# A change to a kernel

A Trainium2 kernel in raw Bass. Each change is traced through the code before it is run; then its result is given, and at the end why.

## The inputs

From the reference program:

~~~python
D_MODEL = 1024
BATCH = 1
SEQ = 256
DEPTH = 2
HEAD_DIM = 64
QBLOCK = 128
ROPE_THETA = 10000.0
PLE_DIM = 256
LN_EPS = 1e-5
RMS_EPS = 1e-6
NEG = -1e30
BIG = 1e30
A_HEADS = 8
IDX_HEADS = 8
IDX_DIM = 64
DSA_TOPK_MAX = 256
B_HEADS = 8
CMP_LEN = 32
CMP_STRIDE = 16
SEL_LEN = 32
SEL_BLOCKS_MAX = 8
WINDOW = 512
C_HEADS = 16
FORGET_BIAS_INIT = 3.0
N_EXPERTS = 64
TOP_K = 8
N_GROUPS = 8
TOPK_GROUPS = 4
D_EXPERT = 256
ROUTED_SCALE = 2.5
EXPERT_BLOCK = 256
N_EVEN = (DEPTH + 1) // 2
N_ODD = DEPTH // 2
ALPHA = (2.0 * DEPTH) ** 0.25
BETA = (8.0 * DEPTH) ** -0.25
MIX_A = A_HEADS * HEAD_DIM
MIX_B = B_HEADS * HEAD_DIM
MIX_EVEN = MIX_A + MIX_B
MIX_ODD = C_HEADS * HEAD_DIM
EVEN_SPLITS = (MIX_A, HEAD_DIM, HEAD_DIM, IDX_HEADS * IDX_DIM, IDX_DIM, IDX_HEADS, MIX_B, 6 * HEAD_DIM, 3 * B_HEADS)
EVEN_COLS = sum(EVEN_SPLITS)
ODD_SPLITS = (MIX_ODD, MIX_ODD, MIX_ODD, C_HEADS)
ODD_COLS = sum(ODD_SPLITS)
kernel_name = 'hybrid_dsa_nsa_fox_moe_trunk'
~~~

The reference program's inputs, by name, type and shape:

~~~text
x: float32 [1, 256, 1024]
p: float32 [2, 1, 256, 256]
ev_w_in: float32 [1, 1024, 2144]
ev_b_gate: float32 [1, 24]
ev_cmp_pos_k: float32 [1, 32, 64]
ev_cmp_w1_k: float32 [1, 2048, 64]
ev_cmp_w2_k: float32 [1, 64, 64]
ev_cmp_pos_v: float32 [1, 32, 64]
ev_cmp_w1_v: float32 [1, 2048, 64]
ev_cmp_w2_v: float32 [1, 64, 64]
ev_w_o: float32 [1, 1024, 1024]
od_w_in: float32 [1, 1024, 3088]
od_b_f: float32 [1, 16]
od_w_o: float32 [1, 1024, 1024]
ln1_g: float32 [2, 1024]
ln1_b: float32 [2, 1024]
ln2_g: float32 [2, 1024]
ln2_b: float32 [2, 1024]
router_w: float32 [2, 1024, 64]
router_bias: float32 [2, 64]
exp_w1: float32 [2, 64, 1024, 256]
exp_w3: float32 [2, 64, 1024, 256]
exp_w2: float32 [2, 64, 256, 1024]
sh_w1: float32 [2, 1024, 256]
sh_w3: float32 [2, 1024, 256]
sh_w2: float32 [2, 256, 1024]
ple_w_gate: float32 [2, 1024, 1024]
ple_w_proj: float32 [2, 256, 1024]
ple_norm_g: float32 [2, 1024]
~~~

## The kernel

This version passes the check below. Parts that the changes do not touch are left out, as marked.

~~~python
from contextlib import ExitStack
import numpy as np
import concourse.bass as bass
from concourse import mybir
ALU = mybir.AluOpType
ACT = mybir.ActivationFunctionType
F32 = mybir.dt.float32
F32R = mybir.dt.float32r
BF16 = mybir.dt.bfloat16
AX_X = mybir.AxisListType.X
P = 128
D = 1024
DC = D // P
# ... lines 14 to 16 left out
HD = 64
# ... lines 18 to 28 left out
CMP_LEN = 32
CMP_STRIDE = 16
N_CMP = (SEQ - CMP_LEN) // CMP_STRIDE + 1
CMP_PAD = 16
NE = 64
# ... lines 34 to 41 left out
ODD_COLS = 3 * D + FOX_HEADS
SLOTS = 64
PAIRS = NE // 2
OCTETS = NE // 8
OSLOT = 8 * SLOTS
TILE_SLOTS = SLOTS // NT
RING = 4
SLOT = 6144
PIECE = 512
UNROLL = 4
# ... lines 52 to 65 left out
def constant_table():
# ... lines 67 to 76 left out
    last = np.arange(N_CMP) * CMP_STRIDE + CMP_LEN - 1
    for c in range(NT):
# ... lines 79 to 81 left out
        ok[:, :N_CMP] = last[None, :] <= (c * P + r)[:, None]
        t[:, C_CBIAS + CMP_PAD * c:C_CBIAS + CMP_PAD * (c + 1)] = np.where(ok, 0.0, NEG)
        t[:, C_CVALID + CMP_PAD * c:C_CVALID + CMP_PAD * (c + 1)] = ok
    t[:N_CMP, C_CCOS:C_CCOS + 32] = cos[last]
    t[:N_CMP, C_CSIN:C_CSIN + 32] = sin[last]
# ... lines 87 to 95 left out
def build_trunk(nc, a, out):
    with ExitStack() as ctx:
# ... lines 98 to 100 left out
        def sem(name):
            if name not in sems:
                sems[name] = ctx.enter_context(nc.semaphore(name))
            return sems[name]
        ps = ctx.enter_context(nc.psum_tensor("ps", [P, 8, 512], F32))
        ring = sb("ring", RING, SLOT)
        const = sb("const", C_END)
        x_tok = sb("x_tok", NT, D)
# ... lines 109 to 114 left out
        y_hi = nc.alloc_sbuf_tensor_at("y_hi", [P, D], F32R, offset=qkT_at)
        y_lo = nc.alloc_sbuf_tensor_at("y_lo", [P, D], F32R, offset=qkT_at + 4 * D)
        x_lo = nc.alloc_sbuf_tensor_at("x_lo", [P, NT, D], F32R, offset=qkT_at + 8 * D)
# ... lines 118 to 124 left out
        x_hi = nc.alloc_sbuf_tensor_at("x_hi", [P, NT, D], F32R, offset=xT_at)
        gates_bf = nc.alloc_sbuf_tensor_at("gates_bf", [P, NT, 3, NE], BF16, offset=proj_at + 4 * DC * OSLOT)
        ident_bf = ctx.enter_context(nc.sbuf_tensor("ident_bf", [P, P], BF16))[:, :]
        causal_bf = ctx.enter_context(nc.sbuf_tensor("causal_bf", [P, P], BF16))[:, :]
        o_tok = sb("o_tok", NT, D)
        gb_row = sb("gb_row", 2, D)
        router_w = sb("router_w", DC, NE)
        router_b = sb("router_b", NE)
# ... lines 133 to 138 left out
        gates = sb("gates", NT, NE)
# ... lines 140 to 154 left out
        v_fox = proj[:, :, :].rearrange("p t n -> p (t n)")[:, 0:NT * D].rearrange("p (t n) -> p t n", t=NT)
# ... lines 156 to 158 left out
        aug_q = proj_flat[:, NT * D:NT * D + 8 * SEQ].rearrange("p (h n) -> p h n", h=8)
# ... lines 160 to 171 left out
        gate_rest = rows[:, 136:136 + NT * NE].rearrange("p (t e) -> p t e", t=NT)
# ... lines 173 to 202 left out
        def static_item(parts, release):
            items.append((parts, release))
        def piece(w, c0, c1):
            n = c1 - c0
            return ((0, DC * n), (DC, n), w.rearrange("(p c) n -> p c n", c=DC)[:, :, c0:c1])
        def piece_by_head(w, c0, c1):
            n = c1 - c0
            return ((0, DC * n), (DC, n), w.rearrange("(c p) n -> p c n", c=DC)[:, :, c0:c1])
        proj_pieces = {
            0: [(512, 1024), (1024, 1536), (1536, 2048), (2048, EVEN_COLS), (0, 512)],
            1: [(3 * D, ODD_COLS)] + [(c, c + PIECE) for c in range(0, 3 * D, PIECE)],
        }
        first_item = {}
        shared_item = {}
        for L in range(DEPTH):
            w_in = a["ev_w_in"][0] if L % 2 == 0 else a["od_w_in"][0]
            w_o = a["ev_w_o"][0] if L % 2 == 0 else a["od_w_o"][0]
            first_item[L] = len(items)
            for n, (c0, c1) in enumerate(proj_pieces[L % 2]):
                static_item([piece(w_in, c0, c1)], ("proj_mm", L, n))
            for n in range(2):
                static_item([piece_by_head(w_o, n * PIECE, (n + 1) * PIECE)], ("wo_mm", L, n))
            shared_item[L] = len(items)
            items.append(("shared", ("shared_down", L, 0)))
            for e in range(NE):
                items.append(("expert", ("exp_down", L, e)))
            static_item([((0, 2 * D), (2, D), a["ple_w_proj"][L].rearrange("(p c) n -> p c n", c=2))], ("ple_mm", L, 0))
            for n in range(2):
                static_item([piece(a["ple_w_gate"][L], n * PIECE, (n + 1) * PIECE)], ("ple_mm", L, 1 + n))
        def release_value(rel):
            what, L, n = rel
            if what == "proj_mm":
                return sem(f"proj_mm{L}"), NT * (n + 1)
            if what == "wo_mm":
                return sem(f"wo_mm{L}"), 2 * (NT - 1) + n + 1
            if what == "shared_down":
                return sem("shared_down"), NT * (L + 1)
# ... lines 240 to 253 stand in the diff
        w1_loaded = [sem(f"w1_loaded{s}") for s in range(RING)]
        def slot_view(k, n, c):
            return ring[:, k % RING, 0:c * n].rearrange("p (c n) -> p c n", c=c)
        def wait_item(eng, k):
# ... lines 258 to 264 stand in the diff
            w1 = ring[:, slot, 0:UP_N].rearrange("p (c f) -> p c f", c=DC)
            w3 = ring[:, slot, UP_N:2 * UP_N].rearrange("p (c f) -> p c f", c=DC)
            w2 = ring[:, slot, DOWN0:DOWN0 + 2 * D].rearrange("p (c n) -> p c n", c=2)
            return w1, w3, w2
        def by_f(h, t):
            return h.rearrange("p (f n) -> p f n", f=2)[:, :, t * P:(t + 1) * P]
        QKT_BATCHES = [((5, 6, 7, 8), 0), ((9,), 2), ((10, 11, 12, 13), 0), ((4,), 2), ((14, 15), 3), ((0, 1, 2, 3), 5)]
        def proj_bank(j, t):
            return 6 + t if j == 4 else 4 + (2 * j + t) % 4
        def rope_views(t, src, n, dst):
            to = o_tok if src == QA else roped
            if src == KS:
                return (proj[:, t, KS:KS + 4 * HD].rearrange("p (n q h k) -> p n q h k", n=2, q=2, h=2)[:, :, 0],
                        roped[:, t, dst * HD:(dst + 4) * HD].rearrange("p (n q h k) -> p n q h k", n=2, q=2, h=2)[:, :, 0],
                        const[:, C_COS + 32 * t:C_COS + 32 * t + 32], const[:, C_SIN + 32 * t:C_SIN + 32 * t + 32])
            return (proj[:, t, src:src + n * HD].rearrange("p (n h k) -> p n h k", n=n, h=2),
                    to[:, t, dst * HD:(dst + n) * HD].rearrange("p (n h k) -> p n h k", n=n, h=2),
                    const[:, C_COS + 32 * t:C_COS + 32 * t + 32], const[:, C_SIN + 32 * t:C_SIN + 32 * t + 32])
        def rope(eng, step, src, dst, cs, sn, tmp, rows_=P):
            n = src.shape[1]
            c = cs.unsqueeze(1).unsqueeze(1)
            s = sn.unsqueeze(1).to_broadcast([rows_, n, 32])
            tmp = tmp[0:rows_, 0:n * 32].rearrange("p (n k) -> p n k", n=n)
            step(eng.tensor_tensor(tmp, src[:, :, 1, :], s, ALU.mult))
            step(eng.tensor_tensor(dst, src, c.to_broadcast([rows_, n, 2, 32]), ALU.mult))
            step(eng.tensor_tensor(dst[:, :, 0, :], dst[:, :, 0, :], tmp, ALU.subtract))
            step(eng.tensor_tensor(tmp, src[:, :, 0, :], s, ALU.mult))
            return eng.tensor_tensor(dst[:, :, 1, :], dst[:, :, 1, :], tmp, ALU.add)
        UNITS = {0: [(what, t, g) for what, t in (("sel", 0), ("win", 0), ("sel", 1), ("dsa", 0), ("win", 1), ("dsa", 1))
                     for g in range(2)],
                 1: [("fox", t, g) for t in range(NT) for g in range(4)]}
        FIRST_UNIT = (0, len(UNITS[0]))
        OUTS = {0: [(7, 0, 3, 4), (6, 0, 7, 0), (7, 1, 9, 4), (6, 1, 11, 0)],
                1: [(6, 0, 1, 0), (7, 0, 3, 4), (6, 1, 5, 0), (7, 1, 7, 4)]}
        CMP_STEP = (6, 12)
        FIRST_SCORES = (1, 2)
        def out_bank(what, g):
            return (6 if g < 2 else 7) if what == "fox" else (6 if what == "dsa" else 7)
        BRANCH = {"sel": (20, 28, VS), "win": (20, 30, VW), "dsa": (0, 8, VA)}
        def n_keys(t):
            return (t + 1) * P
        def unit_slots(g):
            return [4 * g + 2 * j + parity for parity in range(2) for j in range(2)]
        @block.sync
        def _(sp):
            rows_of = "(p c) f -> p (c f)"
            def up_load(slot, w1, w3):
                gate_load(slot, w1)
                lin_load(slot, w3)
            def gate_load(slot, w1):
                sp.dma_start(ring[:, slot, 0:UP_N], w1.rearrange(rows_of, c=DC)).then_inc(w1_loaded[slot], 16)
            def lin_load(slot, w3):
                sp.dma_start(ring[:, slot, UP_N:2 * UP_N], w3.rearrange(rows_of, c=DC)).then_inc(w_loaded[slot], 16)
            def down_load(slot, w2):
                sp.dma_start(ring[:, slot, DOWN0:DOWN0 + 2 * D], w2.rearrange(rows_of, c=2)).then_inc(down_loaded[slot], 16)
            def ffn_load(slot, w1, w3, w2):
                up_load(slot, w1, w3)
                down_load(slot, w2)
            def over_load(L, e):
                up = rows_of
                done = sem(f"over_loaded{L}")
                sp.dma_start(ring[:, 0, 0:UP_N], a["exp_w1"][L, e].rearrange(up, c=DC)).then_inc(done, 16)
                sp.dma_start(ring[:, 0, UP_N:2 * UP_N], a["exp_w3"][L, e].rearrange(up, c=DC)).then_inc(done, 16)
                sp.dma_start(ring[:, 0, DOWN0:DOWN0 + 2 * D], a["exp_w2"][L, e].rearrange(up, c=2)).then_inc(done, 16)
            sp.dma_start(x_tok[:, 0, :], a["x"][0, 0:P, :]).then_inc(sem("x_loaded0"), 16)
            sp.dma_start(ident, a["const"][:, C_ID:C_ID + P]).then_inc(sem("ident_loaded"), 16)
            for L in range(DEPTH):
                k = first_item[L]
                e0 = shared_item[L] + 1
                end = e0 + NE + 3
                while k < end:
# ... lines 336 to 354 stand in the diff
                        with sp.If(flag > 0):
                            sp.wait_ge(sem("exp_down"), (L + 1) * PAIRS)
                            over_load(L, 0)
                            with sp.Fori(1, NE) as e:
                                sp.wait_ge(sem(f"over_added{L}"), e)
                                over_load(L, e)
                            sp.wait_ge(sem(f"over_added{L}"), NE)
                        continue
                    if k >= RING:
                        sp.wait_ge(*release_value(items[k - RING][1]))
                    parts = items[k][0]
                    if parts == "shared":
                        ffn_load(k % RING, a["sh_w1"][L], a["sh_w3"][L], a["sh_w2"][L])
                    elif parts == "expert":
                        e = k - e0
                        ffn_load(k % RING, a["exp_w1"][L, e], a["exp_w3"][L, e], a["exp_w2"][L, e])
                    elif k == 0:
                        (_, (c, n), src), = parts
                        for c0 in (0, 2):
                            sp.dma_start(slot_view(k, n, c)[:, c0:c0 + 2, :], src[:, c0:c0 + 2, :]).then_inc(sem(f"first_rows{c0}"), 16)
                        sp.dma_start(x_tok[:, 1, :], a["x"][0, P:SEQ, :]).then_inc(sem("x_loaded1"), 16)
                        sp.dma_start(slot_view(k, n, c)[:, DC // 2:DC, :], src[:, DC // 2:DC, :]).then_inc(w_loaded[0], 16)
                    else:
                        for (lo, hi), (c, n), src in parts:
                            sp.dma_start(slot_view(k, n, c), src).then_inc(w_loaded[k % RING], 16)
                    if k == 0:
                        sp.dma_start(const[:, P:C_END], a["const"][:, P:C_END]).then_inc(sem("const_loaded"), 16)
                    k += 1
            for t in range(NT):
                for half in range(2):
                    sp.wait_ge(sem(f"ple_out{DEPTH - 1}"), 2 * t + half + 1)
                    cols = slice(half * PIECE, (half + 1) * PIECE)
                    sp.dma_start(out[0, t * P:(t + 1) * P, cols], x_tok[:, t, cols]).then_inc(sem("out_stored"), 16)
            sp.wait_ge(sem("out_stored"), 32 * NT)
        @block.gpsimd
        def _(pool):
            pool.memset(small[:, 0:1024], 0.0).then_inc(sem("small_zero"), 1)
            pool.wait_ge(w_loaded[1], loaded[1])
# ... lines 393 to 418 left out
                pool.dma_start(gb_row[:, 1, :], a[b][L].partition_broadcast(P)).then_inc(sem("gb_loaded"), 16)
            load_layer(0)
            steps = [0]
            def step(ins):
                steps[0] += 1
                ins.then_inc(sem("pool_step"), 1)
                pool.wait_ge(sem("pool_step"), steps[0])
            pool.wait_ge(sem("const_loaded"), 16)
            for n, (src, heads, dst) in enumerate(((KA, 1, 8), (QB, 8, 20), (KS, 2, 28), (QA, 8, 0))):
                if src == QA:
                    pool.wait_ge(sem("cmp_h"), 1)
                for t in range(NT):
                    pool.wait_ge(sem(f"proj_t{t}_0"), (1, 3, 4, 5)[n])
                    ins = rope(pool, step, *rope_views(t, src, heads, dst), rope_tmp[:, :])
                    if t < NT - 1:
                        step(ins)
                ins.then_inc(sem("roped"), 1)
                pool.wait_ge(sem("roped"), n + 1)
            for L in range(DEPTH):
                if L:
                    load_layer(L)
                for v, (what, t, g) in enumerate(UNITS[L % 2]):
                    K = n_keys(t)
                    pool.wait_ge(sem("sc_coef"), FIRST_UNIT[L] + v + 1)
                    part = scores[:, v % 4, 0:4 * K].rearrange("p (s k) -> p s k", s=4)
                    pool.tensor_tensor(part, part, coef[:, v % 4, :].unsqueeze(2).to_broadcast([P, 4, K]), ALU.mult)\
                        .then_inc(sem("sc_scaled"), 1)
                for t in range(NT):
                    pool.wait_ge(sem("ln1_out"), NT * L + t + 1)
                    lo = x_lo[:, t, :].rearrange("p (c n) -> p n c", c=DC)
                    x_t = x_tok[:, t, :].rearrange("p (n c) -> p n c", c=DC)
                    step(pool.tensor_copy(lo, x_t))
                    step(pool.tensor_tensor(lo, x_t, lo, ALU.subtract))
                pool.memset(sel_bf[:, :, :], 0.0).then_inc(sem("sel_bf_zero"), 1)
                pool.wait_ge(sem("shared_up"), NT * (L + 1))
                for t in range(NT):
                    pool.tensor_copy(x_hi[:, t, :].rearrange("p (c n) -> p n c", c=DC),
                                     x_tok[:, t, :].rearrange("p (n c) -> p n c", c=DC)).then_inc(sem("x_split"), 1)
# ... lines 457 to 462 stand in the diff
        def _(pe):
            def transpose_tile(src, t):
                for c in range(DC):
                    ins = pe.transpose(ps[:, 2 * t + c // 4, (c % 4) * P:(c % 4 + 1) * P],
                                       src[:, t, c::DC], ident)
                    if t == 0 and c == DC // 2 - 1:
                        ins.then_inc(sem("xT_tp_half"), 1)
                ins.then_inc(sem("xT_tp"), 1)
            def wait_chunk(j, t, c):
                if c == 0 and t == 0:
                    pe.wait_ge(sem("xT_half"), j + 1)
                elif c == (DC // 2 if t == 0 else 0):
                    wait_tile("xT", j, t)
            def wait_tile(name, j, t):
                pe.wait_ge(sem(name + "_act"), NT * j + t + 1)
                if t > 0:
                    pe.wait_ge(sem(name + "_dve"), (NT - 1) * j + t)
            def unit_scores(L, u):
                what, t, g = UNITS[L % 2][u]
                K = n_keys(t)
                if u >= 2:
                    pe.wait_ge(sem("sc_exp"), FIRST_UNIT[L] + u - 1)
                for j in range(2):
                    heads = [(unit_slots(g)[2 * half + j], slice(HD * half, HD * half + HD),
                              ps[:, 2 * (u % 2) + half, j * K:(j + 1) * K]) for half in range(2)]
                    for h, r, o in heads:
                        q0, k0, _ = BRANCH.get(what, (0, 2 * 8 + 2 * (h // 2), None))
                        ins = pe.matmul(o, qkT[r, (q0 + h) // 2 if what != "fox" else h // 2, t * P:(t + 1) * P],
                                        qkT[r, k0 // 2, 0:K], start=j == 0, stop=False, skip_group_check=True)
                    if what == "fox":
                        for h, r, o in heads:
                            ins = pe.matmul(o, aug_q[r, h // 2, t * P:(t + 1) * P], aug_k[r, 0:K],
                                            start=False, stop=False, skip_group_check=True)
                if u == 0 and L == 0:
                    pe.wait_ge(sem("causal_cast"), 1)
                if what == "dsa":
                    pe.wait_ge(sem("selected"), t + 1)
# ... lines 500 to 592 left out
            def wo(L, t, n, chunks):
                k = shared_item[L] - 2 + n
                if t == 0 and 0 in chunks:
                    wait_item(pe, k)
                w = slot_view(k, PIECE, DC)
# ... lines 598 to 602 left out
            for L in range(DEPTH):
                if L % 2 == 0:
# ... lines 605 to 607 left out
                    def project_first():
                        c0, c1 = proj_pieces[0][0]
                        w = slot_view(0, c1 - c0, DC)
                        def chunks(t, first, last):
                            for c in range(first, last):
# ... lines 613 to 633 left out
                    def index_scores(batch):
                        if batch == 0:
                            pe.wait_ge(sem("qkT_copied"), 2)
                        for n in range(4 * batch, 4 * batch + 4):
                            t, h = n // HEADS, n % HEADS
                            r = slice(HD * (h % 2), HD * (h % 2) + HD)
# ... lines 640 to 651 left out
                    def compressed_hidden(part):
                        if part == 0:
                            pe.wait_ge(sem("cmp_blk"), 1)
                        for l in range(8 * part, 8 * part + 8):
                            for half in range(2):
                                r = slice(HD * half, HD * half + HD)
# ... lines 658 to 723 left out
                else:
# ... lines 725 to 727 left out
                    for t in range(NT):
# ... lines 729 to 737 left out
                        w = slot_view(kq, PIECE, DC)
# ... lines 739 to 748 left out
                    for j in range(1, 4):
                        k = first_item[L] + 1 + j
                        wait_item(pe, k)
                        w = slot_view(k, PIECE, DC)
# ... lines 753 to 766 left out
                    for j in range(2):
                        k = first_item[L] + 5 + j
                        wait_item(pe, k)
                        w = slot_view(k, PIECE, DC)
                        for t in range(NT):
                            last = j == 1 and t == NT - 1
                            if last:
# ... lines 774 to 776 left out
                            for c in range(DC):
                                if last and c % 4 == 0:
# ... lines 779 to 785 left out
                ks = shared_item[L]
# ... lines 787 to 804 left out
                def down_all(slot, tiles=range(NT)):
                    _, _, w2 = ffn_views(slot)
                    for t in tiles:
                        for half in range(2):
                            for f in range(2):
                                ins = pe.matmul(ps[:, 2 * t + half, :], h_all[:, f * SEQ + t * P:f * SEQ + (t + 1) * P],
                                                w2[:, f, half * PIECE:(half + 1) * PIECE], start=(f == 0), stop=(f == 1))
                    return ins
                def router(t, L=L):
# ... lines 814 to 816 left out
                    for c in range(DC):
                        ins = pe.matmul(ps[:, 6 + t, 0:NE], xT[:, c, t * P:(t + 1) * P], router_w[:, c, :],
# ... lines 819 to 824 left out
                wait_item(pe, ks)
                wait_tile("xT", 3 * L + 1, 0)
                up_tile(ks % RING, 0, between).then_inc(sem("shared_up"), 1)
                wait_tile("xT", 3 * L + 1, 1)
                router(1)
                up_tile(ks % RING, 1, None).then_inc(sem("shared_up"), 1)
                pe.wait_ge(sem("shared_h"), NT * L + 1)
                down_all(ks % RING, [0]).then_inc(sem("shared_down"), 1)
                pe.wait_ge(sem("router_dve"), NT * (L + 1))
                for t in range(NT):
                    ins = pe.matmul(ps[:, 6 + t, 0:NE], const[:, C_TRI:C_TRI + P], chosen[:, t, :], start=True, stop=True)
                ins.then_inc(sem("place_mm"), 1)
                pe.wait_ge(sem("shared_h"), NT * L + 2)
                down_all(ks % RING, [1]).then_inc(sem("shared_down"), 1)
                M0 = L * PAIRS
                O0 = L * OCTETS
                def gather(o, j, bank=0, halves=(0, 1)):
                    if j == 0:
                        pe.wait_ge(sem("sel_built"), o + (O0 + 1))
                    for c in halves:
                        by_tile = ps[:, bank + c, :].rearrange("p (e t s) -> p e t s", e=8, t=NT)
                        for t in range(NT):
                            for part in (x_hi, x_lo):
                                ins = pe.matmul(by_tile[:, :, t, :], part[:, t, (2 * j + c) * P:(2 * j + c + 1) * P],
                                                sel[:, t, :].rearrange("p (e s) -> p e s", e=8),
                                                start=(part is x_hi), stop=(part is x_lo), skip_group_check=True)
                    if 1 in halves:
                        ins.then_inc(sem("gathered"), 1)
                def sel_transpose(m, o, u, first=False):
                    if u == 0:
                        pe.wait_ge(sem("sel_bf_built"), o + (O0 + 1))
                    if not first:
                        pe.wait_ge(sem("hT_copied"), m + M0)
                    own = slice(u * P, u * P + P)
                    for t in range(NT):
                        pe.transpose(ps[:, 3, t * HD:(t + 1) * HD].bitcast(BF16), sel_bf[:, t, own], ident_bf)
                    for t in range(NT):
                        cols = slice(2 * m, 2 * m + 2) if isinstance(m, int) else bass.ds(2 * m, 2)
                        ins = pe.matmul(ps[:, 3, SEQ:SEQ + 6], sel_bf[:, t, own], gates_bf[:, t, :, cols],
                                        start=(t == 0), stop=(t == NT - 1))
                    ins.then_inc(sem("selT_tp"), 1)
                def exp_up(m, o, odd, u, par, first):
                    if not first:
                        pe.wait_ge(sem("exp_h"), m + M0)
                    views = [ffn_views((ks + 1 + 2 * par + b) % RING) for b in range(2)]
                    for w in range(2):
# ... lines 871 to 877 stand in the diff
                            if u == 0 and w == 0 and c % 2 == 0:
                                pe.wait_ge(sem("xe_copied"), 4 * o + (4 * O0 + c // 2 + 1))
                            for b in range(2):
                                ins = pe.matmul(ps[b * SLOTS:(b + 1) * SLOTS, 2, w * FE:(w + 1) * FE],
                                                xe(odd, c)[:, u * P + b * SLOTS:u * P + (b + 1) * SLOTS],
                                                views[b][w][:, c, :],
                                                start=(c == 0), stop=(c == DC - 1))
                        ins.then_inc(sem("exp_gate") if w == 0 else sem("exp_up"), 1)
                def h_transpose(m):
                    pe.wait_ge(sem("exp_h"), m + (M0 + 1))
                    pe.wait_ge(sem("selT_copied"), m + (M0 + 1))
                    for f in range(2):
                        ins = pe.transpose(ps[:, 3, f * P:(f + 1) * P], h_exp[:, f::2], ident)
                    ins.then_inc(sem("hT_tp"), 1)
# ... lines 892 to 903 stand in the diff
                                                hT[:, f, b * SLOTS:(b + 1) * SLOTS],
                                                views[b][:, f, half * PIECE:(half + 1) * PIECE], start=(f == 0), stop=(f == 1))
                        if by_half and half == 0:
                            ins.then_inc(sem("down_half"), 1)
                    ins.then_inc(sem("exp_down"), 1)
                def scatter(m, t, par, first, bank=6):
                    if t == 0:
                        pe.wait_ge(sem("y_split"), m + (M0 + 1))
                    if bank == 0:
                        pe.wait_ge(sem("y_added"), 2 * m + 2 * M0)
                    elif not (first and t == 0):
                        pe.wait_ge(sem("y_added"), 2 * m + (2 * M0 + t))
                    for half in range(2):
                        for part in (y_hi, y_lo):
                            ins = pe.matmul(ps[:, bank + half, :], selT[:, par, t * P:(t + 1) * P],
                                            part[:, half * PIECE:(half + 1) * PIECE],
                                            start=(part is y_hi), stop=(part is y_lo))
                    ins.then_inc(sem("scattered"), 1)
                def pe_step(m, o, odd, u, gather_next=True, selT_next=True, scatter_last=True, first=False):
                    par = u % 2
                    exp_up(m, o, odd, u, par, first and M0 == 0)
                    if scatter_last:
                        scatter(m - 1, 0, 1 - par, M0 == 0 and isinstance(m, int) and m == 1)
                    if gather_next:
                        pe.wait_ge(sem("xe_copied"), 4 * o + (4 * O0 + 4 + u))
                        gather(o + 1, u, halves=(0, 1) if scatter_last else (0,))
                    h_transpose(m)
                    if gather_next and not scatter_last:
                        gather(o + 1, u, halves=(1,))
                    if scatter_last:
                        scatter(m - 1, 1, 1 - par, False, bank=6 if gather_next else 0)
                    if selT_next:
                        sel_transpose(m + 1, o + 1 if u == 3 else o, (u + 1) % 4)
                    exp_down(m, par, first and M0 == 0, by_half=not selT_next)
                pe.wait_ge(sem("x_split"), NT * (L + 1))
                gather(0, 0, bank=4)
                pe.wait_ge(sem("shared_added"), NT * L + 1)
                gather(0, 1, bank=0)
# ... lines 942 to 960 left out
                for u in range(4):
                    if u == 1:
                        pe.wait_ge(sem("pT_done"), L + 1)
                    pe_step(PAIRS - 4 + u, OCTETS - 1, False, u, gather_next=False, selT_next=u < 3)
                pe.wait_ge(sem("over_flag"), L + 1)
                flag = pe.value_load(over_int[0:1, 0:1], min_val=0, max_val=1)
                pe.wait_ge(sem("y_added"), 2 * (M0 + PAIRS - 1))
                for half in range(2):
                    if half == 0:
                        pe.wait_ge(sem("y_split_half"), L + 1)
                    else:
                        pe.wait_ge(sem("y_split"), M0 + PAIRS)
                    for t, bank in ((0, 6), (1, 2)):
                        for part in (y_hi, y_lo):
                            ins = pe.matmul(ps[:, bank + half, :], selT[:, 1, t * P:(t + 1) * P],
                                            part[:, half * PIECE:(half + 1) * PIECE],
                                            start=(part is y_hi), stop=(part is y_lo))
                        ins.then_inc(sem("scattered_half") if half == 0 else sem("scattered"), 1)
                with pe.If(flag > 0):
                    pe.wait_ge(sem("y_added"), 2 * (M0 + PAIRS))
# ... lines 981 to 986 left out
                    with pe.Fori(0, NE) as e:
# ... lines 988 to 991 left out
                    pe.wait_ge(sem(f"over_added{L}"), NE)
                kp = ks + 1 + NE
                pe.wait_ge(sem("pT_done"), L + 1)
                wait_item(pe, kp)
                w = slot_view(kp, D, 2)
                for t in range(NT):
                    if t == 1:
                        pe.wait_ge(sem("y_added"), 2 * (M0 + PAIRS) - 1)
                    for half in range(2):
                        for c in range(2):
                            ins = pe.matmul(ps[:, 4 + 2 * t + half, :], ple_pT[:, c, t * P:(t + 1) * P],
                                            w[:, c, half * PIECE:(half + 1) * PIECE], start=(c == 0), stop=(c == 1))
# ... lines 1004 to 1006 left out
                for t in range(NT):
                    for n in range(2):
# ... lines 1009 to 1013 left out
                        w = slot_view(kp + 1 + n, PIECE, DC)
# ... lines 1015 to 1021 left out
        def _(act):
# ... lines 1023 to 1032 left out
            def attention(L):
                units = UNITS[L % 2]
                U, B = len(units), FIRST_UNIT[L]
                for u in range(U + 4):
# ... lines 1037 to 1058 left out
                    for n, (bank, t, last, c0) in enumerate(OUTS[L]):
                        if n % 2 == 0 and u == last + 4:
                            act.wait_ge(sem("pv_mm"), B + last + 1)
# ... lines 1062 to 1076 left out
            for L in range(DEPTH):
# ... lines 1078 to 1080 left out
                if L % 2 == 0:
# ... lines 1082 to 1097 left out
                    def duplicate(name, need, src):
                        act.wait_ge(sem(name), need)
                        if src == 28:
                            two = roped[:, :, src * HD:(src + 4) * HD].rearrange("p t (n q d) -> p t n q d", n=2, q=2)
                            act.activation(two[:, :, :, 1], two[:, :, :, 0], ACT.Copy).then_inc(sem("dup"), 1)
# ... lines 1103 to 1128 left out
                else:
# ... lines 1130 to 1139 left out
                    for j in range(2):
                        act.wait_ge(sem(f"proj_mm{L}"), NT + 8 + 2 * j + 1)
                        act.activation(v_fox[:, 0, j * PIECE:(j + 1) * PIECE], ps[:, 4 + 2 * j, :], ACT.Copy)\
# ... lines 1143 to 1151 left out
                for t in range(NT):
                    act.wait_ge(sem("router_mm"), NT * L + t + 1)
                    act.activation(sig[:, t, :], ps[:, 6 + t, 0:NE], ACT.Exp, scale=-1.0).then_inc(sem("router_e"), 1)
# ... lines 1155 to 1162 left out
                M0 = L * PAIRS
                def later(m, n):
                    return M0 > 0 or not isinstance(m, int) or m >= n
                O0 = L * OCTETS
                def xe_copy(o, odd, j, bank=0):
                    act.wait_ge(sem("gathered"), 4 * o + (4 * O0 + j + 1))
                    if j == 0 and later(o, 2):
                        act.wait_ge(sem("exp_up"), 4 * o + (M0 - 4))
                    act.activation(xe_two(odd, 2 * j), ps[:, bank:bank + 2, :], ACT.Copy).then_inc(sem("xe_copied"), 1)
                def silu(m):
                    act.wait_ge(sem("exp_up"), m + (M0 + 1))
# ... lines 1174 to 1176 left out
                def hT_copy(m):
                    act.wait_ge(sem("hT_tp"), m + (M0 + 1))
                    if later(m, 1):
                        act.wait_ge(sem("exp_down"), m + M0)
                    act.activation(hT, ps[:, 3, 0:2 * P].rearrange("p (f n) -> p f n", f=2), ACT.Copy).then_inc(sem("hT_copied"), 1)
                def selT_copy(m, par):
# ... lines 1183 to 1187 left out
                    act.activation(selT[:, par, :], ps[:, 3, 0:SEQ // 2].bitcast(BF16), ACT.Copy)
                    for b in range(2):
                        rows_b = slice(b * SLOTS, (b + 1) * SLOTS)
                        ins = act.activation(gate_parts[rows_b], ps[rows_b, 3, SEQ + b:SEQ + 6:2], ACT.Copy,
                                             accum_out=slot_gate[rows_b, par:par + 1])
                    ins.then_inc(sem("selT_copied"), 1)
                def y_high(m):
                    act.wait_ge(sem("exp_down"), m + (M0 + 1))
# ... lines 1196 to 1198 left out
                def y_high_by_half(m):
                    act.wait_ge(sem("scattered"), 2 * m + 2 * M0)
                    act.wait_ge(sem("down_half"), L + 1)
                    act.activation(y_hi[:, 0:PIECE], ps[:, 4, :], ACT.Copy).then_inc(sem("y_high_half"), 1)
                    act.wait_ge(sem("exp_down"), m + (M0 + 1))
                    act.activation(y_hi[:, PIECE:D], ps[:, 5, :], ACT.Copy).then_inc(sem("y_high"), 1)
# ... lines 1205 to 1220 left out
                with act.Fori(0, OCTETS // 2 - 1) as i:
# ... lines 1222 to 1226 left out
                for u in range(3):
                    act_step(PAIRS - 4 + u, OCTETS - 1, False, u, gather_next=False)
                act.wait_ge(sem("over_flag"), L + 1)
                flag = act.value_load(over_int[0:1, 0:1], min_val=0, max_val=1)
                act_step(PAIRS - 1, OCTETS - 1, False, 3, gather_next=False, selT_next=False)
                with act.If(flag > 0):
# ... lines 1233 to 1237 left out
                    with act.Fori(0, NE) as e:
# ... lines 1239 to 1243 left out
                for t in range(NT):
                    act.wait_ge(sem(f"ple_mm{L}"), t + 1)
                    act.activation(roped[:, t, 0:D], ps[:, 4 + 2 * t:6 + 2 * t, :], ACT.Square,
# ... lines 1247 to 1251 left out
                for t in range(NT):
                    for half in range(2):
                        act.wait_ge(sem(f"ple_mm{L}"), NT + 2 * t + half + 1)
                        act.wait_ge(sem("ple_sq"), NT * (L + 1))
                        act.activation(roped[:, t, half * PIECE:(half + 1) * PIECE], ps[:, 2 * t + half, :], ACT.Sigmoid)\
                           .then_inc(sem("ple_sig"), 1)
        @block.vector
        def _(dve):
# ... lines 1260 to 1306 left out
            def attention(L):
                units = UNITS[L % 2]
                U, B = len(units), FIRST_UNIT[L]
                for u in range(U + 4):
# ... lines 1311 to 1340 left out
                    for n, (bank, t, last, c0) in enumerate(OUTS[L]):
                        if n % 2 == 1 and u == last + 4:
                            dve.wait_ge(sem("pv_mm"), B + last + 1)
# ... lines 1344 to 1353 left out
            def layer_norm(L, which, other):
                j = 3 * L + which - 1
                summed = x_tok if which == 1 else y_acc
                for t in range(NT):
                    for half in range(2):
                        xs = summed[:, t, half * PIECE:(half + 1) * PIECE]
# ... lines 1360 to 1374 left out
            for L in range(DEPTH):
# ... lines 1376 to 1380 left out
                if L % 2 == 0:
# ... lines 1382 to 1388 left out
                    def compressed_blocks():
# ... lines 1390 to 1393 left out
                        for half in range(2):
                            rows_l = slice(half * CMP_STRIDE, (half + 1) * CMP_STRIDE)
# ... lines 1396 to 1460 left out
                else:
# ... lines 1462 to 1485 left out
                    for j in range(2):
# ... lines 1487 to 1489 left out
                        dve.tensor_copy(v_fox[:, 1, j * PIECE:(j + 1) * PIECE], ps[:, 4 + 2 * j + 1, :])\
# ... lines 1491 to 1530 left out
                for t in range(NT):
                    ins = dve.tensor_tensor(place[:, t, :], ps[:, 6 + t, 0:NE], chosen[:, t, :], ALU.mult)
# ... lines 1533 to 1536 left out
                M0 = L * PAIRS
                def later(m, n):
                    return M0 > 0 or not isinstance(m, int) or m >= n
                O0 = L * OCTETS
                def one_hot(dst, o):
                    cols = slice(8 * o, 8 * o + 8) if isinstance(o, int) else bass.ds(8 * o, 8)
                    for t in range(NT):
                        own = (dst[:, t, :].rearrange("p (e s) -> p e s", e=8) if dst is sel else
                               dst[:, t, :].rearrange("p (e t s) -> p e t s", e=8, t=NT)[:, :, t, :])
                        ins = dve.tensor_tensor(own, place[:, t, cols].unsqueeze(2).to_broadcast([P, 8, TILE_SLOTS]),
# ... lines 1547 to 1564 left out
                def gate_h(m, par):
# ... lines 1566 to 1569 left out
                    dve.scalar_tensor_tensor(h_exp, h_silu, slot_gate[:, par:par + 1], ps[:, 2, FE:2 * FE], ALU.mult, ALU.mult)\
# ... lines 1571 to 1584 left out
                def y_low_by_half(m):
                    dve.wait_ge(sem("y_high_half"), L + 1)
                    dve.tensor_tensor(y_lo[:, 0:PIECE], ps[:, 4, :], y_hi[:, 0:PIECE], ALU.subtract).then_inc(sem("y_split_half"), 1)
                    dve.wait_ge(sem("y_high"), m + (M0 + 1))
                    dve.tensor_tensor(y_lo[:, PIECE:D], ps[:, 5, :], y_hi[:, PIECE:D], ALU.subtract).then_inc(sem("y_split"), 1)
                def add_last(t, half, bank):
                    ys = y_acc[:, t, half * PIECE:(half + 1) * PIECE]
# ... lines 1592 to 1594 left out
                    else:
                        dve.wait_ge(sem("scattered"), 2 * (M0 + PAIRS - 1) + t + 1)
                        dve.tensor_tensor(ys, ps[:, bank + half, :], ys, ALU.add).then_inc(sem("y_added"), 1)
                        dve.wait_ge(sem("y_added"), 2 * (M0 + PAIRS - 1) + t + 1)
                def stats_of(t, half):
                    seq(dve.bn_stats(stats[:, t, half, :], y_acc[:, t, half * PIECE:(half + 1) * PIECE]))
                def dve_step(m, o, u, build=True, build_bf=True, add=True, second=6):
# ... lines 1602 to 1608 left out
                    if isinstance(m, int) and m == PAIRS - 1:
# ... lines 1610 to 1612 left out
                    if isinstance(m, int) and PAIRS - 3 <= m < PAIRS - 1:
                        add_residual(m - (PAIRS - 3), m)
# ... lines 1615 to 1627 left out
                with dve.Fori(1, OCTETS - 2) as o:
                    for u in range(4):
                        dve_step(4 * o + u, o, u)
                for u in range(4):
                    dve_step(PAIRS - 8 + u, OCTETS - 2, u, build=False)
                for u in range(3):
                    dve_step(PAIRS - 4 + u, OCTETS - 1, u, build=False, build_bf=False, second=0)
                dve.wait_ge(sem("over_flag"), L + 1)
                flag = dve.value_load(over_int[0:1, 0:1], min_val=0, max_val=1)
                dve_step(PAIRS - 1, OCTETS - 1, 3, build=False, build_bf=False, second=0)
# ... lines 1638 to 1643 left out
                with dve.If(flag > 0):
                    with dve.Fori(0, NE) as e:
# ... lines 1646 to 1648 left out
                        for t in range(NT):
                            ins = dve.scalar_tensor_tensor(y_acc[:, t, :], ps[:, 2 * t:2 * t + 2, :].rearrange("p b n -> p (b n)"),
                                                           gates_over[:, t, bass.ds(e, 1)], y_acc[:, t, :], ALU.mult, ALU.add)
                        ins.then_inc(sem(f"over_added{L}"), 1)
                    dve.wait_ge(sem(f"over_added{L}"), NE)
                    for half in range(2):
                        dve.bn_stats(stats[:, 0, half, :], y_acc[:, 0, half * PIECE:(half + 1) * PIECE])                           .then_inc(sem(f"over_added{L}"), 1)
                    dve.wait_ge(sem(f"over_added{L}"), NE + 2)
# ... lines 1657 to 1659 left out
                for t in range(NT):
                    dve.wait_ge(sem("ple_sq"), NT * L + t + 1)
                    rsqrt(ple_ss[:, t:t + 1], 1.0 / D, RMS_EPS)
# ... lines 1663 to 1666 left out
                for t in range(NT):
                    for half in range(2):
                        cols = slice(half * PIECE, (half + 1) * PIECE)
                        dve.wait_ge(sem("ple_sig"), 2 * NT * L + 2 * t + half + 1)
                        seq(dve.tensor_tensor(y_acc[:, t, cols], y_acc[:, t, cols], roped[:, t, cols], ALU.mult))
                        dve.tensor_tensor(x_tok[:, t, cols], x_tok[:, t, cols], y_acc[:, t, cols], ALU.add)\
                           .then_inc(sem(f"ple_out{L}"), 1)
_INS = ['x', 'p', 'ev_w_in', 'ev_b_gate', 'ev_cmp_pos_k', 'ev_cmp_w1_k', 'ev_cmp_w2_k', 'ev_cmp_pos_v',
        'ev_cmp_w1_v', 'ev_cmp_w2_v', 'ev_w_o', 'od_w_in', 'od_b_f', 'od_w_o', 'ln1_g', 'ln1_b', 'ln2_g', 'ln2_b',
        'router_w', 'router_bias', 'exp_w1', 'exp_w3', 'exp_w2', 'sh_w1', 'sh_w3', 'sh_w2', 'ple_w_gate',
        'ple_w_proj', 'ple_norm_g']
def kernel(**inputs):
# ... lines 1679 to 1688 left out
    out = nc.dram_tensor("out_0_dram", (1, SEQ, D), _mybir.dt.float32, kind="ExternalOutput").ap()
# ... lines 1690 to 1692 left out
~~~

## The check

Each version is built for the chip and then run in the instruction-level simulator with its race detector on. The run must end, and the outputs must be finite and agree with the reference within bounds. A version can fail by a data race, a semaphore race, a deadlock, NaN or inf, wrong values, a read of memory that it has not written, or a refusal by the build. The simulator fills memory that was never written with NaN and refuses most reads of bytes that still belong to an earlier tile.

## Change 1, to the kernel above

~~~diff
--- before.py
+++ after.py
@@ -240,14 +240,16 @@
             if what == "exp_down":
                 return sem("exp_down"), L * PAIRS + n // 2 + 1
             return sem(f"ple_mm{L}"), NT * 2 + n if n else NT
-        loaded, down_loaded_at = [], []
-        total, down_total = [0] * RING, [0] * RING
+        loaded, w1_loaded_at, down_loaded_at = [], [], []
+        total, w1_total, down_total = [0] * RING, [0] * RING, [0] * RING
         for k, (parts, (_, _, e)) in enumerate(items):
             ffn = parts in ("shared", "expert")
             signals = not (parts == "expert" and e >= UNROLL and e % 2)
             total[k % RING] += 16 * ((1 if ffn else len(parts)) if signals else 0)
-            down_total[k % RING] += 16 if ffn and signals else 0
+            down_total[k % RING] += 32 if parts == "expert" and e >= NE - 2 else 16 if ffn and signals else 0
+            w1_total[k % RING] += 16 if ffn and signals else 0
             loaded.append(total[k % RING])
+            w1_loaded_at.append(w1_total[k % RING])
             down_loaded_at.append(down_total[k % RING])
         w_loaded = [sem(f"w_loaded{s}") for s in range(RING)]
         down_loaded = [sem(f"down_loaded{s}") for s in range(RING)]
@@ -258,7 +260,7 @@
             eng.wait_ge(w_loaded[k % RING], loaded[k])
             if items[k][0] == "shared":
                 eng.wait_ge(down_loaded[k % RING], down_loaded_at[k])
-                eng.wait_ge(w1_loaded[k % RING], down_loaded_at[k])
+                eng.wait_ge(w1_loaded[k % RING], w1_loaded_at[k])
         UP_N = DC * FE
         DOWN0 = 2 * UP_N
         def ffn_views(slot):
@@ -336,19 +338,32 @@
                     if k == e0 + UNROLL:
                         def two_slots(s, c0, c1):
                             return ring[:, s:s + 2, c0:c1] if s + 1 < RING else ring[:, s::1 - RING, c0:c1]
-                        with sp.Fori(1, NE // UNROLL) as i:
-                            for u in range(0, UNROLL, 2):
-                                s = (e0 + u) % RING
-                                two = bass.ds(i * UNROLL + u, 2)
-                                sp.wait_ge(sem("exp_gate"), i * 2 + (L * PAIRS + u // 2 - 1))
-                                sp.dma_start(two_slots(s, 0, UP_N), a["exp_w1"][L, two].rearrange("e (p c) f -> p e (c f)", c=DC))\
-                                  .then_inc(w1_loaded[s], 16)
-                                sp.wait_ge(sem("exp_up"), i * 2 + (L * PAIRS + u // 2 - 1))
-                                sp.dma_start(two_slots(s, UP_N, 2 * UP_N), a["exp_w3"][L, two].rearrange("e (p c) f -> p e (c f)", c=DC))\
-                                  .then_inc(w_loaded[s], 16)
-                                sp.wait_ge(sem("exp_down"), i * 2 + (L * PAIRS + u // 2 - 1))
+                        def pair_load(i, u, halves=False):
+                            s = (e0 + u) % RING
+                            e = i * UNROLL + u
+                            two = slice(e, e + 2) if isinstance(i, int) else bass.ds(e, 2)
+                            sp.wait_ge(sem("exp_gate"), i * 2 + (L * PAIRS + u // 2 - 1))
+                            sp.dma_start(two_slots(s, 0, UP_N), a["exp_w1"][L, two].rearrange("e (p c) f -> p e (c f)", c=DC))\
+                              .then_inc(w1_loaded[s], 16)
+                            sp.wait_ge(sem("exp_up"), i * 2 + (L * PAIRS + u // 2 - 1))
+                            sp.dma_start(two_slots(s, UP_N, 2 * UP_N), a["exp_w3"][L, two].rearrange("e (p c) f -> p e (c f)", c=DC))\
+                              .then_inc(w_loaded[s], 16)
+                            sp.wait_ge(sem("exp_down"), i * 2 + (L * PAIRS + u // 2 - 1))
+                            if not halves:
                                 sp.dma_start(two_slots(s, DOWN0, DOWN0 + 2 * D), a["exp_w2"][L, two].rearrange("e (p c) f -> p e (c f)", c=2))\
                                   .then_inc(down_loaded[s], 16)
+                                return
+                            for half in range(2):
+                                cols = slice(half * PIECE, (half + 1) * PIECE)
+                                for b in range(2):
+                                    w2 = ring[:, (s + b) % RING, DOWN0:DOWN0 + 2 * D].rearrange("p (c f) -> p c f", c=2)
+                                    sp.dma_start(w2[:, :, cols], a["exp_w2"][L, e + b].rearrange("(p c) f -> p c f", c=2)[:, :, cols])\
+                                      .then_inc(down_loaded[(s + half) % RING], 16)
+                        with sp.Fori(1, NE // UNROLL - 1) as i:
+                            for u in range(0, UNROLL, 2):
+                                pair_load(i, u)
+                        pair_load(NE // UNROLL - 1, 0)
+                        pair_load(NE // UNROLL - 1, 2, halves=True)
                         k = e0 + NE
                         sp.wait_ge(sem("over_flag"), L + 1)
                         flag = sp.value_load(over_int[0:1, 0:1], min_val=0, max_val=1)
@@ -457,6 +472,8 @@
                 pool.wait_ge(sem("place_max"), L + 1)
                 pool.partition_all_reduce(over_all, over_row, P, bass.bass_isa.ReduceOp.max).then_inc(sem("place_all"), 1)
                 pool.wait_ge(sem("exp_up"), L * PAIRS + PAIRS - 4)
+                last = shared_item[L] + 1 + NE - 1
+                pool.wait_ge(down_loaded[last % RING], down_loaded_at[last])
                 load_rows(L, 1)
                 load_rows(L, 2)
         @block.tensor
@@ -871,7 +888,7 @@
                         for b in range(2 if m < 2 else 1):
                             k = ks + 1 + 2 * par + b
                             if w == 0:
-                                pe.wait_ge(w1_loaded[k % RING], 16 * (m // 2) + down_loaded_at[k])
+                                pe.wait_ge(w1_loaded[k % RING], 16 * (m // 2) + w1_loaded_at[k])
                             else:
                                 pe.wait_ge(w_loaded[k % RING], 16 * (m // 2) + loaded[k])
                         for c in range(DC):
@@ -892,12 +909,15 @@
                 def exp_down(m, par, first, by_half=False):
                     for b in range(2 if m < 2 else 1):
                         k = ks + 1 + 2 * par + b
-                        pe.wait_ge(down_loaded[k % RING], 16 * (m // 2) + down_loaded_at[k])
+                        pe.wait_ge(down_loaded[k % RING], 16 * (m // 2) + (16 if by_half else 0) + down_loaded_at[k])
                     pe.wait_ge(sem("hT_copied"), m + (M0 + 1))
                     if not first:
                         pe.wait_ge(sem("y_split"), m + M0)
                     views = [ffn_views((ks + 1 + 2 * par + b) % RING)[2] for b in range(2)]
                     for half in range(2):
+                        if half and by_half:
+                            k = ks + 2 + 2 * par
+                            pe.wait_ge(down_loaded[k % RING], 32 + down_loaded_at[k])
                         for f in range(2):
                             for b in range(2):
                                 ins = pe.matmul(ps[b * SLOTS:(b + 1) * SLOTS, 4 + half, :],
~~~

### Trace

1. Hunks in order, no judgement.
 - Totals: adds `w1_total`/`w1_loaded_at`, and `down_total` grows by 32 for experts 62 and 63.
 - `wait_item`: the `w1_loaded` threshold of a shared item now reads `w1_loaded_at`.
 - SP: the loop body becomes `pair_load`. `Fori(1, 15)` is followed by two unrolled calls with i = 15, the second issuing four half-column w2 DMAs on `down_loaded[s]` and `down_loaded[s+1]`.
 - Pool: an added wait on `down_loaded[last % RING]` before `load_rows`.
 - PE `exp_up`: its w1 threshold uses `w1_loaded_at`.
 - PE `exp_down`: `+16` on the first wait when `by_half`, and a new wait before half 1.

2. Item numbering. Layer 0 has 5 projection and 2 output items, so shared is k = 7, experts are 8..71 and ple is 72..74. Layer 1 starts at 75 with 7 + 2 items, so shared is 84, experts are 85..148 and ple is 149..151. Expert 0 sits in slot 0 in layer 0 and in slot 1 in layer 1.

3. Layer 0 `down_total`. Slot 3 gets 16 from shared and 16 from expert 3, giving 32. Slot 2 gets 16 from expert 2. Experts 6, 10, ..., 58 add 14 x 16 = 224 to slot 2, giving 240; expert 62 adds 32, giving 272. Expert 63 adds 32 to slot 3, giving 64. Slot 0 ends at 16 + 15 x 16 = 256 and slot 1 at 16. The conditional parses as 32, else (16 or 0), and static items have list `parts`, so their index never takes the 32 branch.

4. Increments issued against that table. `pair_load(15, 2, halves=True)` has s = 2. The target `down_loaded[(s + half) % RING]` gives two DMAs of 16 to slot 2's semaphore (half 0, both experts) and two to slot 3's (half 1, both experts). That is 32 and 32, equal to the table. The semaphores are indexed by half while the destination `(s + b) % RING` is indexed by expert; this matters for the consumer.

5. Consumer at m = 31, par = 1. `by_half=not selT_next` with `selT_next=u < 3` makes only u = 3 of the last octet split. First wait: k = ks + 3 (expert 2), threshold 16 x 15 + 16 + 16 = 272. Slot 2 stands at 240 after i = 14, so 272 needs the full increment of both half-0 DMAs. The half-0 matmuls read columns 0..511 of both slots, exactly those DMAs' bytes. Half 1: k = ks + 4 (expert 3), threshold 32 + 32 = 64, which needs both half-1 DMAs. Each wait covers what it guards.

6. Can two DMAs sharing one semaphore let a wait pass early? The Trainium skill's DMA page warns that another transfer's partial completions can fill a count. Here each threshold equals the whole sum then issued, so no partial mix reaches it. The earlier DMA on slot 2 (i = 14) was awaited by `exp_down` for m = 29, and SP waits for count 30 before issuing the halves. Slot 3's earlier expert-3 load was awaited at m = 1, where `range(2 if m < 2 else 1)` covers both b. Nothing older is in flight.

7. Middle trip: m = 13, i = 6, par = 1. `exp_down` waits 96 + 16 = 112, and loads i = 1..6 give 16 + 96 = 112. `exp_up` with w1 waits 96 + `w1_loaded_at` of expert 2 (16) = 112, matched by `w1_loaded[s]`. At m = 30, par = 0, `pair_load(15, 0)` supplies the fifteenth signal: 240 + 16 = 256. The removed trip i = 15 is replaced with the same three waits: 29, 29, 29 for u = 0 and 30, 30, 30 for u = 2, plus 32 L.

8. Layer 1 wraps: u = 2 gives s = 3 and the second slot is 0. w1 and w3 use the stepped view `ring[:, s::1 - RING, ...]`, slots 3 and 0; the halves use `(s + b) % RING`, also 3 and 0. Slot 3: 64 + 16 for expert 2 = 80; at m = 31 the need is 80 + 256 = 336, and 80 + 224 + 32 = 336. Slot 0: 256 + 16 (shared) + 16 (expert 3) = 288, then 320; the wait is 32 + 288 = 320. The shared item at 84 needs `down_loaded[0]` 272, and its w1 count is 256 + 16 = 272 in its own list. In slot 3 the w1 and down totals now differ, which is what the second list accounts for.

9. Are old bytes overwritten too soon? m = 29 last read the pair's w2 slots. `sp.wait_ge(sem("exp_down"), i * 2 + (L * PAIRS + u // 2 - 1))` requires count 30, so m = 29's matmuls are complete. Slots 2 and 3 are next refilled by items 74 and 75, released at count 32, which PE raises only after both waits of step 5; the loads have landed. `over_load` also waits for count 32.

10. Shapes. `exp_w2[L, e + b]` viewed as `(p c) f` with c = 2 gives [128, 2, 512] after the column cut; the destination w2 cut gives the same. Element (p, c, f) lands at c x 1024 + f, the layout of the earlier `(c f)` copy and of `ffn_views`. i = 15 gives experts 62 and 63, in bounds. The partition is dim 0 on the SBUF side.

11. Pool wait. `last` is 71, then 148: thresholds 64 on slot 3 and 320 on slot 0, both reachable. Can a cycle form? The halves need `exp_down` 30, and the printed PE path there needs y_split, hT_copied and weights. PE also needs `pT_done` before m = 29. Its producer and the `load_rows` body are left out; the visible portion fills `gb_row`, and an earlier `load_layer(L)` exists. No printed line makes PE, ACT or DVE wait for these rows before m = 31, so no cycle is visible.

12. Could later increments disturb Pool's wait? Slot 3's next down increment is layer 1's expert 2, k = 87, issued after wo_mm of item 83. Layer 1 attention needs `sc_scaled` from Pool, which comes after Pool's wait. In layer 1 slot 0 gains nothing after 320.

13. PE's new wait sits between the bank 4 and bank 5 groups. SP issues all four DMAs without depending on half 0, so the wait ends; `down_half` still follows bank 4's last matmul.

14. No fault was found. The riskiest access is the half-1 read of both experts' columns, closed by `pe.wait_ge(down_loaded[k % RING], 32 + down_loaded_at[k])`. The remaining doubt is the unseen `load_rows` body and any unseen use of the altered counts. The forecast is a pass.

Verdict before the run: it passes the check (chance of passing: 88 in 100).

### Result

The version passed the check. It also gave the right result on a Trainium2 chip.

## Why change 1 passed

A near version failed with a semaphore race:

~~~text
SemaphoreRace: PE (I-3661) waits for semaphore $106 down_loaded2 >= 272, which can be met by SP (I-142) (incremented it to 256), SP (I-143) (incremented it to 272) and also by SP (I-144) (incremented it to 288), SP (I-145) (incremented it to 304): on hardware the wait may pass after either.
~~~

From that version to this one (the hunks that bear on the fault; 3 others are left out):

~~~diff
--- before.py
+++ after.py
@@ -241,12 +241,14 @@
                 return sem("exp_down"), L * PAIRS + n // 2 + 1
             return sem(f"ple_mm{L}"), NT * 2 + n if n else NT
-        loaded, down_loaded_at = [], []
-        total, down_total = [0] * RING, [0] * RING
+        loaded, w1_loaded_at, down_loaded_at = [], [], []
+        total, w1_total, down_total = [0] * RING, [0] * RING, [0] * RING
         for k, (parts, (_, _, e)) in enumerate(items):
             ffn = parts in ("shared", "expert")
             signals = not (parts == "expert" and e >= UNROLL and e % 2)
             total[k % RING] += 16 * ((1 if ffn else len(parts)) if signals else 0)
-            down_total[k % RING] += 0 if not ffn or not signals else 64 if parts == "expert" and e == NE - 2 else 16
+            down_total[k % RING] += 32 if parts == "expert" and e >= NE - 2 else 16 if ffn and signals else 0
+            w1_total[k % RING] += 16 if ffn and signals else 0
             loaded.append(total[k % RING])
+            w1_loaded_at.append(w1_total[k % RING])
             down_loaded_at.append(down_total[k % RING])
         w_loaded = [sem(f"w_loaded{s}") for s in range(RING)]
@@ -357,5 +359,5 @@
                                     w2 = ring[:, (s + b) % RING, DOWN0:DOWN0 + 2 * D].rearrange("p (c f) -> p c f", c=2)
                                     sp.dma_start(w2[:, :, cols], a["exp_w2"][L, e + b].rearrange("(p c) f -> p c f", c=2)[:, :, cols])\
-                                      .then_inc(down_loaded[s], 16)
+                                      .then_inc(down_loaded[(s + half) % RING], 16)
                         with sp.Fori(1, NE // UNROLL - 1) as i:
                             for u in range(0, UNROLL, 2):
@@ -915,6 +917,6 @@
                     for half in range(2):
                         if half and by_half:
-                            k = ks + 1 + 2 * par
-                            pe.wait_ge(down_loaded[k % RING], 16 * (m // 2) + 48 + down_loaded_at[k])
+                            k = ks + 2 + 2 * par
+                            pe.wait_ge(down_loaded[k % RING], 32 + down_loaded_at[k])
                         for f in range(2):
                             for b in range(2):
~~~

The easiest place to break is the wait before the half-0 matmuls in `exp_down` at m = 31, because four w2 DMAs for experts 62 and 63 are then in flight together.

The line that keeps it right is `.then_inc(down_loaded[(s + half) % RING], 16)`. In layer 0 both half-0 DMAs raise slot 2's semaphore from 240 to 272, and both half-1 DMAs raise slot 3's from 32 to 64. PE waits for 272, then for `32 + down_loaded_at[k]` = 64. Each wait asks for everything issued on its semaphore by then, so no other increment can stand in.

The near version put all four on `down_loaded[s]`, giving 256, 272, 288 and 304. Its message says that `down_loaded2 >= 272`, meant for the first two, could also be met by the increments to 288 and 304.

The rule is in the message and in the Trainium skill's DMA page: with two DMAs in flight on one semaphore, the later one's early engine completions can fill the count before the earlier has landed. By that page the near version's hazard is real on hardware; no chip run of the near version is shown. This version gave the right result on the chip.

The trace in hindsight. Steps 4 to 6 decided it: the semaphore is chosen by half while the slot is chosen by expert, and the thresholds 272 and 64 equal the full sums issued. Step 8's layer 1 counts, 336 on slot 3 and 320 on slot 0, recount correctly too.

Step 6 asked the very question that the near version failed on. Step 11 left open the `load_rows` body and the producer of `pT_done`; the pass shows that no deadlock arose there in this run. Step 12's dependence of layer 1 attention on `sc_scaled` rests on consumer lines that are left out.

To carry over. When one load is split into DMAs awaited in stages, check that each stage's threshold equals all increments issued on its semaphore by then, or that every increment beyond it is ordered after the wait or after the increments that the wait counts. If later-stage DMAs on the same semaphore can already be in flight and their increments are ordered after neither, the earlier wait does not prove that its own data has landed.
